# A change to a kernel

A Trainium2 kernel in Tile. Each change is traced through the code before it is run; then its result is given, and at the end why.

## The inputs

From the reference program:

~~~python
D_MODEL = 1024
BATCH = 1
SEQ = 2048
DEPTH = 1
GRID_W = 64
MIX_WIDTH = 2 * D_MODEL
HG_WIDTH = MIX_WIDTH // 2
HG_HEAD_DIM = 128
HG_HEADS = HG_WIDTH // HG_HEAD_DIM
HG_CHUNK = 32
NA_WIDTH = MIX_WIDTH - HG_WIDTH
NA_HEAD_DIM = 64
NA_HEADS = NA_WIDTH // NA_HEAD_DIM
NA_ROWS_MAX = 8
NA_KC = 16
NA_SPAN = 2 * NA_KC
IN_COLS = 5 * HG_WIDTH + 4 * NA_WIDTH
ADA_COLS = 3 * D_MODEL
DEEPNORM_ALPHA = (2 * DEPTH) ** 0.25
DEEPNORM_BETA = (8 * DEPTH) ** -0.25
LN_EPS = 1e-5
RMS_EPS = 1e-6
kernel_name = "hymba_hgrn2_natten_deepnorm_encoder"
_drawn_inputs = setup_inputs
def setup_inputs(seed: int = 0) -> dict:
    key = jax.random.key(seed)
    ks = jax.random.split(key, 12)
    f32 = jnp.float32
    x = jax.random.normal(ks[0], (BATCH, SEQ, D_MODEL), f32)
    c = jax.random.normal(ks[1], (BATCH, D_MODEL), f32)
    ada_w = jax.random.normal(ks[2], (DEPTH, D_MODEL, ADA_COLS), f32) * D_MODEL ** -0.5
    ada_b = jax.random.normal(ks[3], (DEPTH, ADA_COLS), f32) * 0.02
    w_in = jax.random.normal(ks[4], (DEPTH, D_MODEL, IN_COLS), f32) * D_MODEL ** -0.5
    lb_logits = jax.random.normal(ks[5], (2, DEPTH, HG_WIDTH), f32)
    hg_norm_g = 1.0 + 0.02 * jax.random.normal(ks[6], (DEPTH, HG_HEAD_DIM), f32)
    rpb = jax.random.normal(ks[7], (DEPTH, NA_HEADS, 2 * NA_ROWS_MAX - 1, 2 * NA_KC - 1), f32) * 0.1
    w_out = jax.random.normal(ks[8], (DEPTH, MIX_WIDTH, D_MODEL), f32) * (MIX_WIDTH ** -0.5 * DEEPNORM_BETA)
    ln_g = 1.0 + 0.02 * jax.random.normal(ks[9], (DEPTH, D_MODEL), f32)
    ln_b = 0.02 * jax.random.normal(ks[10], (DEPTH, D_MODEL), f32)
    return {"x": x, "c": c, "ada_w": ada_w, "ada_b": ada_b, "w_in": w_in, "lb_logits": lb_logits,
            "hg_norm_g": hg_norm_g, "rpb": rpb, "w_out": w_out, "ln_g": ln_g, "ln_b": ln_b}
def setup_inputs(seed=0):
    import zlib
    import numpy as np
    out = dict(_drawn_inputs(seed))
    spreads = {}
    factors = {'ada_b': 4.584, 'hg_norm_g': 68.912, 'rpb': 62.222, 'ln_g': 22.032, 'ln_b': 23.242}
    for name, (base, spread) in spreads.items():
        noise = np.random.default_rng([zlib.crc32(name.encode()), seed]).standard_normal(out[name].shape)
        drawn = base * np.exp(spread * noise) if base else spread * noise
        out[name] = __import__('jax').numpy.asarray(drawn.astype(out[name].dtype))
    for name, factor in factors.items():
        out[name] = (out[name] * factor).astype(out[name].dtype)
    return out
~~~

## The kernel

This version passes the check below. Parts that the changes do not touch are left out, as marked.

~~~python
import math
from contextlib import ExitStack, contextmanager, nullcontext
from itertools import chain
import concourse.bass as bass
import concourse.tile as tile
from concourse import mybir
from concourse.masks import make_identity
from concourse._compat import with_exitstack
F32 = mybir.dt.float32
F32R = mybir.dt.float32r
U32 = mybir.dt.uint32
AF = mybir.ActivationFunctionType
ALU = mybir.AluOpType
PSUM = bass.MemoryType.PSUM
D = 1024
SEQ = 2048
P = 128
KT = D // P
HALF = 1024
GRP = 512
# ... lines 21 to 26 left out
LN_EPS = 1e-5
PRI = 1500
RMS_EPS = 1e-6
KS = (0, 8, 24, 32)
WR = 4
@with_exitstack
def body(ctx: ExitStack, tc: tile.TileContext, t):
    nc = tc.nc
    dve, act, pool, pe = nc.vector, nc.scalar, nc.gpsimd, nc.tensor
    dma = nc.sync.dma_start
    x, out = t["x"], t["out"]
    cp = ctx.enter_context(tc.tile_pool(name="cp", bufs=1))
    pp = ctx.enter_context(tc.tile_pool(name="pp", bufs=2, space=PSUM))
    main = ctx.enter_context(ExitStack())
    hp = main.enter_context(tc.tile_pool(name="hp", bufs=1))
    wp = main.enter_context(tc.tile_pool(name="wp", bufs=2))
    sh = main.enter_context(tc.tile_pool(name="sh", bufs=2))
    cur = {}
    @contextmanager
    def psum_phase(name, psb, pmap={}):
        with tc.tile_pool(name="p" + name, bufs=1, space=PSUM, reuse_waits="tile") as q:
            cur.update(psum=q, ps=psb, map=pmap)
            yield
    @contextmanager
    def phase(name, bufs, smap={}):
        with tc.tile_pool(name=name, bufs=1, reuse_waits="tile") as p:
            cur.update(pool=p, bufs=bufs, smap=smap)
            yield
    def dram(name, shape, dt=F32):
        if name in t:
            return t[name]
        return nc.dram_tensor(name, shape, dt, kind="Internal").ap()
# ... lines 59 to 61 left out
    c_d = dram("c_d", (D,))
# ... lines 63 to 68 left out
    nv_d = [dram(f"nv{i}", (SEQ, 256)) for i in range(4)]
# ... lines 70 to 78 left out
    def nm(s):
        cnt[0] += 1
        return f"{s}_{cnt[0]}"
    def tl(tag, dt=F32, shape=None):
        if tag in cur["smap"]:
            tag = cur["smap"][tag]
            return sh.tile([P, 512], dt, tag=tag, name=nm(tag), bufs=SH[tag])
        return cur["pool"].tile([P, 512] if shape is None else shape, dt, tag=tag, name=nm(tag), bufs=cur["bufs"].get(tag, 1))
    def short(dt=F32):
        return tl("s", dt)
    def ps(tag="mx"):
        if tag == "pj":
            return pp.tile([P, 512], F32, tag=tag, name=nm("pj"))
        tag = cur["map"].get(tag, tag)
        return cur["psum"].tile([P, 512], F32, tag=tag, name=nm("ps"), bufs=cur["ps"][tag])
    act.preload_act_table_set("natural_log_exp_and_others")
    ident = cp.tile([P, P], F32, name="ident")
    make_identity(nc, ident)
    ones = cp.tile([P, P], F32R, name="ones")
    pool.memset(ones.bitcast(F32), 1.0)
    eps_ln = cp.tile([P, 1], F32, name="eps_ln")
    pool.memset(eps_ln, LN_EPS)
# ... lines 101 to 136 stand in the diff
            mod["h"] = [short(), short()]
            for i in range(2):
                dma(mod["h"][i], c_d[i * 512:(i + 1) * 512].rearrange("(o n) -> o n", o=1).to_broadcast([P, 512]))
        mod[m] = [tl("x"), tl("x")]
        for i in range(2):
            dma(mod[m][i], t["ada_w"][16 + m][:, i * 512:(i + 1) * 512])
    def gate_sum(m):
        at = adab[:, 16 + m:17 + m]
        for i, dst in enumerate((gsum[:, m:m + 1], gatec[:, m:m + 1])):
            w = mod[m][i]
            pinned(dve.tensor_tensor_reduce(w, w, mod["h"][i], scale=1.0, scalar=at, op0=ALU.mult, op1=ALU.add, accum_out=dst))
            at = dst
        if m == KT - 1:
            dma(gate_d.rearrange("m p -> p m"), gatec)
    def rstd_of(dst, var):
        n = dst.shape[1]
        v = cp.tile([P, n], F32, tag=f"rs_v{n}", name=nm("v"), bufs=2)
        dve.tensor_scalar(v, var, 1.0, LN_EPS, op0=ALU.mult, op1=ALU.add)
        l = cp.tile([P, n], F32, tag=f"rs_l{n}", name=nm("l"), bufs=2)
        act.activation(l, v, AF.Ln)
        act.activation(dst, l, AF.Exp, scale=-0.5)
        dve.tensor_mul(l, dst, dst)
        dve.tensor_mul(l, l, v)
        dve.tensor_scalar(l, l, -0.5, 1.5, op0=ALU.mult, op1=ALU.add)
        dve.tensor_mul(dst, dst, l)
    def x_load(g, pre=None):
        xs = []
        for i in range(4):
            xt = [pre if pre and i == 0 else tl("x"), tl("x")]
            r0 = g * GRP + i * P
            for a in range(2):
                dma(xt[a], x[r0:r0 + P, a * 512:(a + 1) * 512])
            xs.append(xt)
        return xs
    def x_stats(xs, pin=lambda x: x):
        mv = cp.tile([P, 4, 2], F32, tag="xmv", name=nm("xmv"), bufs=2)
        for i in range(4):
            x_stat(xs[i], mv[:, i, :], pin)
        return x_rate(mv)
    def x_stat(xt, mv, pin=lambda x: x):
        st = cp.tile([P, 2, 6], F32, tag="bnst", name=nm("bnst"), bufs=4)
        for a in range(2):
            pin(dve.bn_stats(st[:, a, :], xt[a]))
        dve.bn_aggr(mv, st)
    def x_rate(mv):
        r = cp.tile([P, 4], F32, tag="xr", name=nm("xr"), bufs=2)
        rstd_of(r, mv[:, :, 1])
        b = cp.tile([P, 4], F32, tag="xb", name=nm("xb"), bufs=2)
        dve.scalar_tensor_tensor(b, mv[:, :, 0], -1.0, r, op0=ALU.mult, op1=ALU.mult)
        return mv, r, b
    def x_scale(xs, how, a, on_act=2):
        mv, r, b = how
        for i in range(4):
            if i < on_act:
                act.activation(xs[i][a], xs[i][a], AF.Identity, scale=r[:, i:i + 1], bias=b[:, i:i + 1])
            else:
                dve.tensor_scalar(xs[i][a], xs[i][a], mv[:, i, 0:1], r[:, i:i + 1], op0=ALU.subtract, op1=ALU.mult)
    def h_piece(xs, k, hi, lo, early=False):
        pt = ps("hx")
        for i in range(4):
            pe.transpose(pt[:, i * P:(i + 1) * P], xs[i][k // 4][:, (k % 4) * P:(k % 4 + 1) * P], ident)
        tmp = short()
        act.activation(tmp, pt, AF.Identity, scale=scale1[:, k:k + 1], bias=shift[:, k:k + 1])
        if early:
            act.activation(hi, tmp, AF.Copy)
            return lambda: dve.tensor_tensor(lo, tmp, hi, op=ALU.subtract)
        dve.tensor_copy(hi, tmp)
        dve.tensor_tensor(lo, tmp, hi, op=ALU.subtract)
    hts = {}
    def h_alloc():
        for g in range(2):
            for k in range(KT):
                for s in range(2):
                    hts[g, k, s] = hp.tile([P, GRP], F32R, tag=f"h{g}_{k}_{s}", name=nm("h"))
    def load_split(src, nb, alloc=None, pri=PRI, raws=None):
        his, los = [], []
        with tc.high_priority(offset=pri):
            for i in range(nb):
                raw = raws() if raws else wp.tile([P, 512], F32, tag="wraw", name=nm("wr"), bufs=WR)
                dma(raw, src(i))
                if alloc:
                    hi, lo = alloc("wh"), alloc("wl")
                else:
                    hi = wp.tile([P, 512], F32R, tag="whi", name=nm("wh"), bufs=4)
                    lo = wp.tile([P, 512], F32R, tag="wlo", name=nm("wl"), bufs=4)
                act.activation(hi, raw, AF.Copy)
                dve.tensor_tensor(lo, raw, hi, op=ALU.subtract)
                his.append(hi)
                los.append(lo)
        return his, los
    def proj_mm(pz, his, los, g, k):
        wh = his[k // 4][:, (k % 4) * P:(k % 4 + 1) * P]
# ... lines 229 to 237 stand in the diff
                for tp in range(2):
                    for i in range(2):
                        g, o = divmod(((t2 * 2 + tp) * 2 + i) * P, GRP)
                        hh, hl = (hts[g, k, s][:, o:o + P] for s in range(2))
                        for n, (a, b) in enumerate(((hh, wh), (hh, wl), (hl, wh))):
                            pe.matmul(pzs[tp][:, i * 256:(i + 1) * 256], a, b, start=(k == 0 and n == 0 and i == 0), stop=(k == KT - 1 and n == 2), skip_group_check=True)
                if k % 2:
                    if k == KT - 1:
                        for tp, pz in enumerate(pzs):
                            v = tl("vo")
                            with tc.high_priority(offset=PRI):
                                act.activation(v, pz, AF.Copy)
                                r0 = half * HALF + (t2 * 2 + tp) * 256
# ... lines 251 to 257 stand in the diff
    def lower_bounds():
        pinned(dve.tensor_tensor(lbt, lg, lg, op=ALU.subtract))
        act.activation(lbt, lbt, AF.Exp)
        dve.reciprocal(lg, lbt)
        dve.tensor_mul(lbt, lbt, lg)
        dve.tensor_tensor(lbt, lbt, lbt, op=ALU.subtract)
        dve.tensor_scalar(l1m, lbt, -1.0, 1.0, op0=ALU.mult, op1=ALU.add)
        act.activation(l1m, l1m, AF.Ln)
    normg = cp.tile([P, 1], F32, name="normg")
    sfb, pdb, pd_i, msk = [], [], [0], {}
    def hgrn_init():
        p = cur["pool"]
        msk["mskd"] = p.tile([P, 3, 32], F32, tag="mskd", name="mskd")
        dma(msk["mskd"], t["mskd"])
        for i in range(2):
            b = p.tile([P, 2 * P], F32, tag=f"pdb{i}", name=f"pdb{i}")
# ... lines 274 to 277 left out
    def sigmoid(e):
        dve.tensor_scalar_min(e, e, ECAP)
        act.activation(e, e, AF.Ln, bias=1.0)
        act.activation(e, e, AF.Exp, scale=-1.0)
    def rms_out(u, g, o_sb, sg, tok, lag=1):
        sq = tl("t")
        act.activation(sq, o_sb, AF.Square)
# ... lines 285 to 287 left out
        dve.tensor_tensor(sl_, sq, sh_, op=ALU.subtract)
        for _ in range(lag):
            yield
        pss = ps("ss")
        pe.matmul(pss, ones, sh_, start=True, stop=False)
        pe.matmul(pss, ones, sl_, start=False, stop=True)
        r = tl("t")
        act.activation(r, pss, AF.Ln, scale=1.0 / 128.0, bias=eps_rms)
        act.activation(r, r, AF.Exp, scale=-0.5)
        dve.tensor_mul(r, r, o_sb)
        yv = tl("t")
        dve.tensor_tensor(yv, r, sg, op=ALU.mult)
# ... lines 300 to 303 left out
    KUS = 0.68
    def hgrn_dense(u, half, bygroup=False, reload=None, feed=None):
        st = {"e": {}, "q": {}, "v": {}, "sg": {}}
        def out(n, g, pz):
# ... lines 308 to 322 left out
            else:
                with tc.high_priority(offset=PRI):
                    gt = tl("gt")
# ... lines 326 to 329 left out
                sg = tl("sg")
                dve.tensor_tensor(sg, gt, r, op=ALU.mult)
                st["sg"][g] = sg
        for gs in ((0,), (1,)) if bygroup else ((0, 1),):
            for n, c0 in HCOL:
                wv = t["w_in"][(c0 + u * P) // P]
                his, los = feed.take(2) if feed else load_split(lambda i: wv[:, i * 512:(i + 1) * 512], 2)
                for g in gs:
                    pz = ps("pj")
# ... lines 339 to 350 left out
    HTOT = 2 * len(HCOL) * KT * KUS
# ... lines 352 to 492 left out
            po = ps("po")
# ... lines 494 to 542 left out
        for _ in tail:
# ... lines 544 to 546 left out
    def hgrn_tail(u, half, sgs, ubs, decs, qibs, os_, decb_all):
        R = None
# ... lines 549 to 554 left out
        for g in (1, 0):
            po = os_[g]
            pend = []
            for b in range(3, -1, -1):
# ... lines 559 to 568 left out
                R = rn
# ... lines 570 to 593 left out
                po = ps("pc")
# ... lines 595 to 600 left out
        rows = tint.rearrange("a j q r h k -> (a j q) (r h k)").rearrange("(x y) m -> y x m", y=P)
        src = bigt.rearrange("p (o m) -> p o m", o=1).to_broadcast([P, 3, 448])
        pinned(dma(rows[:, :, 0:448], src))
        pinned(dma(rows[:, :, 960:1408], src))
    def bias_rows():
        rp = cp.tile([120, 62], F32, name="rp")
        for hh in range(2):
            src = t["rpb"][0, hh * 15, 0:1]
            pinned(dma(rp[:, hh * 31:hh * 31 + 31], bass.AP(src.tensor, src.offset, [[930, 8], [31, 15], [1, 31]])))
        return rp
    def bias_tables(rp):
        nbt = tl("nb", shape=[P, 3072])
        pool.memset(nbt, BIG)
        def put(j, i0, i1, kc0, dk, s0, ds):
            n = i1 - i0
            o = j * 1024 + i0 * 64 + kc0
            dst = bass.AP(nbt.tensor, nbt[:, o:o + 1].offset, [[nbt.ap[0][0], 120], [64 + dk, n], [32, 2], [1, 16]])
            src = bass.AP(rp.tensor, rp[:, s0:s0 + 1].offset, [list(rp.ap[0]), [ds, n], [31, 2], [1, 16]])
            pinned(dve.tensor_scalar(dst, src, 8.0, None, op0=ALU.mult))
        put(0, 0, 9, 0, 0, 15, -1)
        put(0, 9, 16, 1, 1, 7, 0)
        put(1, 0, 16, 0, 1, 7, 0)
        put(2, 0, 8, 8, 1, 7, 0)
        put(2, 8, 16, 16, 0, 7, -1)
        pinned(dma(nb_d, nbt[0:120]))
    def bias_pair(p):
        src = nb_d[p * 15:(p + 1) * 15].rearrange("r (q m) -> r q m", m=64)
# ... lines 628 to 649 left out
        src, to = nv_d[p2][half * HALF + KS[j], 0:1], nw_d[p2][j, half * (HALF // 2), 0:1]
        paced(dma(flat(to, to.offset, (32 * 256, 16), (1, 32 * 256)), flat(src, src.offset, (GW * 256, 16), (1, 32 * 256))))
    def expand():
        for _ in range(8):
# ... lines 654 to 681 left out
    NCOL = (("q", 5120), ("k", 6144), ("g", 8192))
    NCOL0 = (("k", 6144), ("q", 5120), ("g", 8192))
    def evac(pt):
        raw = tl("raw")
        with tc.high_priority(offset=PRI):
            act.activation(raw, pt, AF.Copy)
        return raw
    class Feed:
# ... lines 690 to 697 left out
                        raw = wp.tile([P, 512], F32, tag="wraw", name=nm("wr"), bufs=WR)
                        dma(raw, wv[:, i * 512:(i + 1) * 512])
                        self.raws[-1].append(raw)
        def split(self, n):
            self.load(n)
            while len(self.tiles) < min(n, len(self.cts)):
                self.tiles.append(([], []))
                for raw in self.raws[len(self.tiles) - 1]:
                    hi = wp.tile([P, 512], F32R, tag="whi", name=nm("wh"), bufs=4)
                    lo = wp.tile([P, 512], F32R, tag="wlo", name=nm("wl"), bufs=4)
                    tc.keep_in_program_order(act.activation(hi, raw, AF.Copy))
                    dve.tensor_tensor(lo, raw, hi, op=ALU.subtract)
                    for x, y in zip(self.tiles[-1], (hi, lo)):
                        x.append(y)
    class Chunks:
        def __init__(self, srcs):
            self.srcs, self.raws, self.tiles, self.taken, self.due = srcs, [], [], 0, []
            self.load(WR)
        def load(self, n):
            while len(self.raws) < min(n, len(self.srcs)):
                with tc.high_priority(offset=PRI):
                    raw = wp.tile([P, 512], F32, tag="wraw", name=nm("wr"), bufs=WR)
                    dma(raw, self.srcs[len(self.raws)])
                    self.raws.append(raw)
        def split(self):
            n = len(self.tiles)
            if n == len(self.srcs):
                return
            raw = self.raws[n]
            hi = wp.tile([P, 512], F32R, tag="whi", name=nm("wh"), bufs=4)
            lo = wp.tile([P, 512], F32R, tag="wlo", name=nm("wl"), bufs=4)
            pinned(act.activation(hi, raw, AF.Copy))
            dve.tensor_tensor(lo, raw, hi, op=ALU.subtract)
            self.tiles.append((hi, lo))
            self.load(n + 1 + WR)
        def free(self, lag=2):
            self.due.append(lag)
        def tick(self):
            self.due = [n - 1 for n in self.due]
            while self.due and self.due[0] <= 0:
                self.due.pop(0)
                self.split()
        def take(self, n):
            self.taken += n
            return Part(self, self.taken - n, 0), Part(self, self.taken - n, 1)
    class Part:
        def __init__(self, feed, at, s):
            self.feed, self.at, self.s = feed, at, s
# ... lines 746 to 752 stand in the diff
            r += [t["w_in"][c // P + u][:, i * 512:(i + 1) * 512] for _, c in NCOL0 for i in range(2)]
        return r + [t["w_in"][c // P][:, i * 512:(i + 1) * 512] for _, c in HCOL for i in range(2)]
    def first_stream(st, feed):
        if st.p % 2 == 0:
            for _ in vproj(t["w_v"][st.p // 2], nv_d[st.p // 2], 0, feed):
                feed.tick()
                yield 2.9
        todo = []
        for n, c in NCOL0:
            his, los = feed.take(2)
            for g in range(2):
                pz = ps("pj")
                for k in range(KT):
                    proj_mm(pz, his, los, g, k)
                    if k == KT - 1:
                        st.raws[n][g] = evac(pz)
                        todo = [(n, g)]
                    if g == 1 and k % 4 == 3:
                        feed.free()
                    feed.tick()
                    if k == 1 and todo:
                        st.piece(*todo.pop())
                    yield KUS
        st.piece(*todo.pop())
    def natten_stream(p, half, feed=None, bygroup=False):
        raws = {n: [None, None] for n, _ in NCOL}
        def gen():
            for gs in ((0,), (1,)) if bygroup else ((0, 1),):
                for n, c in NCOL:
                    if feed:
# ... lines 783 to 786 left out
                        his, los = feed.tiles[i]
                    else:
                        wv = t["w_in"][(c + p * P) // P]
                        his, los = load_split(lambda i: wv[:, i * 512:(i + 1) * 512], 2)
                    for g in gs:
                        pz = ps("pj")
# ... lines 793 to 800 left out
    NLEN = 2 * len(NCOL) * KT * KUS
    VLEN = 8 * 2.9
# ... lines 803 to 808 left out
    KBASE = (0, 4)
    KPIECE = (((0, 8, 0, 0), (8, 12, 1, 0)), ((0, 8, "k0", 0), (8, 12, "k1", 0), (12, 16, 0, 0), (16, 20, 0, 256), (20, 28, 1, 0)))
    keysets = []
    mirrors = []
    class Prep:
# ... lines 814 to 821 left out
        def src(self, n, R):
# ... lines 823 to 870 left out
        def piece(self, n, g):
            if n == "k":
                self.k(g)
                dma(nk_d[self.p][:, 256:768] if g else nk_d[self.p][:, 0:256], self.raws[n][g] if g else self.raws[n][g][:, 256:512])
            elif g:
                dma({"q": nq_d, "g": ng_d}[n][self.p], self.raws[n][g])
            elif n == "q":
                self.q(0)
            else:
                self.gate(0)
# ... lines 881 to 885 left out
    class Natten:
# ... lines 887 to 900 left out
                scs = [ps("sc"), ps("sc")]
# ... lines 902 to 941 left out
        def turned(self, R, ss):
            nch = (TILE[R][1] * 32 + P - 1) // P
            pts = []
            for hh, s in enumerate(ss):
                ptp = ps("pt")
                for c in range(nch):
                    pe.transpose(ptp[:, c * P:(c + 1) * P], s[:, c * P:(c + 1) * P], ident)
                pt = tl("pt")
# ... lines 950 to 958 left out
                self.po[R] = ps("po")
# ... lines 960 to 986 left out
    def natten_woven(st, nxt, pipe, extra=None, finish=False):
# ... lines 988 to 996 left out
        if st.half == 0:
            for i in (0, 2):
# ... lines 999 to 1005 left out
                yield 2
                tasks(i + 1)
            if finish:
                sums(pipe, 0)
                yield 1
            return
        for i in range(0, len(n.order), 2):
            R, js = n.order[i][0], [j for _, j in n.order[i:i + 2]]
            soft = n.scores(R, js)
            pipe.append([n, R, js[0], soft[0]()])
            sums(pipe, 3)
            yield 1
            turn(pipe, 3)
            pipe.append([n, R, js[1], soft[1]()])
            yield 2
            tasks(i)
            turn(pipe, 3)
            yield 1
            tasks(i + 1)
    def turn(pipe, n):
        if len(pipe) >= n:
            m, r, c, ss = pipe[-n]
            pipe[-n][3] = m.turned(r, ss)
    def sums(pipe, keep):
        while len(pipe) > keep:
            m, r, c, pts = pipe.pop(0)
            m.sums(r, c, pts)
    SH = {"e": 8, "q": 4, "vt": 4, "gt": 2, "sg": 4, "bk": 4}
    HPS = ({"tr": 1, "pu": 1, "pa": 1, "pb": 1, "po": 2}, {"ss": "po", "pc": "po"})
    SPS = ({"sc": 2, "pt": 2, "po": 2}, {"hx": "pt"})
# ... lines 1036 to 1042 stand in the diff
    SM0 = {"raw": "e", "Q": "q", "sg": "sg", "e": "e", "q": "q", "vo": "vt", "gt": "gt"}
# ... lines 1044 to 1133 stand in the diff
                st.piece(n, g)
        for _ in range(2):
            feed.free(0)
# ... lines 1137 to 1143 stand in the diff
        pipe, xs = [], {}
        def rows(g):
            xs[g] = x_load(2 + g)
        how = {}
        def stats(g):
            how[g] = x_stats(xs[g], pinned)
        def scale(g, a):
            x_scale(xs[g], how[g], a)
        def piece(g, k):
            a, b = short(F32R), short(F32R)
            h_piece(xs[g], k, a, b)
            dma(hs[k][:, 0, g * GRP:(g + 1) * GRP], a.bitcast(F32))
            dma(hs[k][:, 1, g * GRP:(g + 1) * GRP], b.bitcast(F32))
        slots = {i: [] for i in range(32)}
        slots[0].append((bias_pair, 1))
        for m in range(8):
# ... lines 1160 to 1162 left out
        for g, i in ((0, 10), (1, 21)):
            slots[i].append((rows, g))
            slots[i + 1].append((stats, g))
            slots[i + 2].append((scale, g, 0))
            slots[i + 3].append((scale, g, 1))
            for k in range(KT):
                slots[i + 3 + k].append((piece, g, k))
        for u in range(2, 8):
            slots[4 * u - 6].append((bias_pair, u))
        for w in range(8):
            extra = {i: slots[4 * w + i] for i in range(4)}
            if w < 7:
                nxt = Prep(w + 1, 0, {n: [None, None] for n, _ in NCOL})
                dense, total, steps = first_stream(nxt, feed), NLEN + (0 if w % 2 == 0 else VLEN), 8
            else:
                nxt, dense, total, steps = None, hgrn_dense(0, 0, feed=feed), HTOT, 9
# ... lines 1179 to 1181 left out
    def border_dense(dense):
# ... lines 1183 to 1187 left out
        yield from vstream(1)
# ... lines 1189 to 1195 left out
    def weave(mix, dense, total, steps, last=0, lead=0.0):
        got, done, cum = [], [0.0], 0.0
        def upto(x):
            while done[0] < x and not got:
                try:
                    done[0] += next(dense)
                except StopIteration as e:
                    got.append(e.value)
        share = HTOT / total if last else 1.0
        upto(lead)
        while True:
            try:
                cum += next(mix)
            except StopIteration as e:
                tail = e.value
                break
            upto(lead + (total * share - lead) * cum / steps)
        if last:
            for i, _ in enumerate(tail):
                upto(total * (share + (1 - share) * (i + 1) / last))
        upto(1e9)
# ... lines 1217 to 1227 stand in the diff
                hts[g, k, s] = hp.tile([P, GRP], F32R, tag=f"h{g}_{k}_{s}", name=nm("h"))
                dma(hts[g, k, s].bitcast(F32), hs[k][:, s, g * GRP:(g + 1) * GRP])
    with psum_phase("h", *HPS), phase("h", HB, SMH), tc.manual_schedule(engines={mybir.EngineType.PE}):
        hgrn_init()
        aside.append(wo_prepare())
        aside.append(expand())
        tail = iter(())
        for i in range(16):
            half, u = divmod(i, 8)
            if i < 15:
                nxt = hgrn_dense((i + 1) % 8, (i + 1) // 8, i in (6, 7), reload if i == 6 else None)
                tail, st = weave(hgrn(u, half, st, tail), nxt, HTOT, HSUM, lead=20 * KUS if i == 0 else 0.0)
            else:
                raws, dense = natten_stream(0, 1)
                st0 = Prep(0, 1, raws)
                for n in ("q", "k0", "k1", "g"):
                    st0.fetch(n)
                weave(hgrn(u, half, st, tail), border_dense(dense), BTOT, HSUM, 9)
    wo, parts = {}, {}
    def load_wo(k, n, hi, lo, eng):
        raw = tl("wr")
        dma(raw, t["w_out"][k * P:(k + 1) * P, n * 512:(n + 1) * 512])
        act.activation(hi, raw, AF.Copy)
        eng.tensor_tensor(lo, raw, hi, op=ALU.subtract)
        wo[k, n] = (hi, lo)
    turns = []
    def in_turn(dst, src):
        with ExitStack() as stack:
            for z in turns[-1:] + mirrors[-4:]:
                stack.enter_context(tc.issue_after(z.ins))
            turns.append(pinned(dma(dst, src)))
# ... lines 1259 to 1264 left out
        raw = alloc() if alloc else wp.tile([P, 512], F32, tag="wraw", name=nm("yr"), bufs=WR)
        put(raw.rearrange("p (a b) -> p a b", b=P), yq[q][:, :, tt * P:(tt + 1) * P])
        return raw
    def y_load(tt, q, alloc=None):
        raw = y_raw(tt, q)
        if alloc:
            hi, lo = alloc(), alloc()
        else:
            hi = wp.tile([P, 512], F32R, tag="whi", name=nm("yh"), bufs=4)
            lo = wp.tile([P, 512], F32R, tag="wlo", name=nm("yl"), bufs=4)
        act.activation(hi, raw, AF.Copy)
        pool.tensor_tensor(lo, raw, hi, op=ALU.subtract)
# ... lines 1277 to 1282 left out
    def y_split(*tts, alloc=None):
        for tt in tts:
            for q in range(2):
                if alloc:
                    hi, lo = (tl(z, F32R) for z in alloc)
                else:
                    hi = wp.tile([P, 512], F32R, tag="whi", name=nm("yh"), bufs=4)
                    lo = wp.tile([P, 512], F32R, tag="wlo", name=nm("yl"), bufs=4)
# ... lines 1291 to 1293 left out
    def y_mm(pz, n, q, yhl, i, first, last):
        kk = slice(i * P, (i + 1) * P)
        yh, yl = yhl
        wh, wl = wo[q * 4 + i, n]
# ... lines 1298 to 1306 left out
    def out_stream(tts):
        blocks = [(n, tt) for n in range(2) for tt in tts]
        pz = {}
        def half(b, q, i):
            n, tt = b
            if q == 0 and i == 0:
                pz[b] = ps("pj")
# ... lines 1314 to 1337 left out
        st = cp.tile([P, 2, 6], F32, tag="bnst", name=nm("bnst"), bufs=4)
# ... lines 1339 to 1349 left out
        mv = cp.tile([P, 2], F32, tag="bnmv", name=nm("bnmv"), bufs=4)
# ... lines 1351 to 1358 left out
    NE = 4
# ... lines 1360 to 1363 left out
        st = st0
# ... lines 1365 to 1372 left out
        for _ in range(12):
# ... lines 1374 to 1376 left out
        feed = Feed(cts)
        feed.at = 0
# ... lines 1379 to 1405 left out
        pzs = {}
# ... lines 1407 to 1414 left out
        for src, tag in ((t["ln_g"], "lnc"), (t["ln_b"], "lnc"), (gate_row, "lnd")):
# ... lines 1416 to 1450 left out
    off, low, fw = i // 16 != j // 16, i < 16, i <= j
# ... lines 1452 to 1466 left out
~~~

## The check

Each version is built for the chip and then run in the instruction-level simulator with its race detector on. The run must end, and the outputs must be finite and agree with the reference within bounds. A version can fail by a data race, a semaphore race, a deadlock, NaN or inf, wrong values, a read of memory that it has not written, or a refusal by the build. The simulator fills memory that was never written with NaN and refuses most reads of bytes that still belong to an earlier tile. Tile gives a tile its slot at its first write; tiles of one tag take their slots in the order in which the code first writes them, while other ready work may be reordered; a deadlock over slots is found when the kernel is built.

## Change 1, to the kernel above

~~~diff
--- before.py
+++ after.py
@@ -101,36 +101,17 @@
     eps_rms = cp.tile([P, 1], F32, name="eps_rms")
     pool.memset(eps_rms, RMS_EPS)
     adab = cp.tile([P, 24], F32, name="adab")
-    dma(adab, t["ada_b"])
     adab1 = cp.tile([P, KT], F32, name="adab1")
     shift = cp.tile([P, KT], F32, name="shift")
     scale1 = cp.tile([P, KT], F32, name="scale1")
     gatec = cp.tile([P, KT], F32, name="gatec")
     mod = {}
     def pinned(ins):
-        return tc.keep_in_program_order(ins)
+        return ins if cur.get("manual") else tc.keep_in_program_order(ins)
     def paced(ins):
         mm = next(i for i in reversed(nc.cur_bb.bb.instructions) if i.engine == mybir.EngineType.PE)
         tc.add_manual_dep(ins.ins, mm.name, mybir.DependencyInfo(mybir.DependencyClass.Sync, mybir.DependencyReason.DATA), reason="paced")
         return ins
-    def mod_init():
-        mod["c"] = tl("cb", shape=[P, D])
-        cs = [cp.tile([P, KT], F32, name=f"cs{i}") for i in range(2)]
-        dma(cs[0], t["c"])
-        act.activation(cs[1], cs[0], AF.Exp, scale=-1.0)
-        sigmoid(cs[1])
-        dve.tensor_mul(cs[1], cs[0], cs[1])
-        act.dma_start(c_d.rearrange("(p k) -> p k", k=KT), cs[1])
-        act.dma_start(mod["c"], c_d.rearrange("(o n) -> o n", o=1).to_broadcast([P, D]))
-        dve.tensor_scalar(adab1, adab[:, 8:16], 1.0, 1.0, op0=ALU.mult, op1=ALU.add)
-    def mod_load(k):
-        for j in (k, 8 + k):
-            mod["w", j] = tl("ada", shape=[P, D])
-            dma(mod["w", j], t["ada_w"][j])
-    def mod_sum(k):
-        for j, dst, bias in ((k, shift, adab), (8 + k, scale1, adab1)):
-            w, c = mod["w", j], slice(k, k + 1)
-            pinned(dve.tensor_tensor_reduce(w, w, mod["c"], scale=1.0, scalar=bias[:, c], op0=ALU.mult, op1=ALU.add, accum_out=dst[:, c]))
     gsum = cp.tile([P, KT], F32, name="gsum")
     def gate_load(m):
         if m == 0:
@@ -229,9 +210,9 @@
         wl = los[k // 4][:, (k % 4) * P:(k % 4 + 1) * P]
         for n, (a, b) in enumerate(((wh, hts[g, k, 0]), (wh, hts[g, k, 1]), (wl, hts[g, k, 0]))):
             pe.matmul(pz, a, b, start=(k == 0 and n == 0), stop=(k == KT - 1 and n == 2))
-    def vproj(src, dst, half, feed=None):
-        his, los = feed.take(4) if feed else load_split(lambda i: src[:, i * 512:(i + 1) * 512], 4)
-        for t2 in range(2):
+    def vproj(src, dst, half, feed=None, w=None, t2s=(0, 1)):
+        his, los = w or (feed.take(4) if feed else load_split(lambda i: src[:, i * 512:(i + 1) * 512], 4))
+        for t2 in t2s:
             pzs = [ps("pj"), ps("pj")]
             for k in range(KT):
                 wh, wl = (w[k // 2][:, (k % 2) * 256:(k % 2 + 1) * 256] for w in (his, los))
@@ -251,7 +232,7 @@
                                 dma(dst[r0:r0 + 256].rearrange("(i p) c -> p i c", p=P), v.rearrange("p (i c) -> p i c", c=256))
                     if feed and t2:
                         feed.free(1)
-                    yield None
+                    yield k
     lbt = cp.tile([P, 16], F32, name="lbt")
     l1m = cp.tile([P, 16], F32, name="l1m")
     lg = cp.tile([P, 16], F32, name="lbl")
@@ -746,7 +727,7 @@
         def __getitem__(self, i):
             return self.feed.tiles[self.at + i][self.s]
     def first_srcs():
-        r = [t["w_v"][0][:, i * 512:(i + 1) * 512] for i in range(4)]
+        r = []
         for u in range(1, 8):
             if u % 2 == 0:
                 r += [t["w_v"][u // 2][:, i * 512:(i + 1) * 512] for i in range(4)]
@@ -1036,7 +1017,7 @@
     NPS0 = ({"sp": 4, "po": 1, "hx": 1}, {"sc": "sp", "pt": "sp"})
     NPS = ({"sp": 4, "po": 2}, {"sc": "sp", "pt": "sp"})
     HB = {"c": 3, "qi0": 1, "qi1": 2, "v": 2, "pm": 1, "ub": 1, "Sf": 5, "Sb": 5, "pd": 1, "dec": 4, "decb": 1, "dsuf": 1, "g": 3, "ei": 1, "de": 2, "ke": 1, "kx": 1, "qx": 1, "x": 4, "t": 2, "cl": 3, "rh": 1, "rl": 1}
-    SB_ = {"cb": 1, "ada": 6, "x": 16, "nb": 1}
+    SB_ = {"cb": 1, "ada": 6, "x": 8, "nb": 1}
     NB0 = {"V": 6, "pbuf": 4, "pt": 4, "yv": 1, "bias": 3, "x": 8, "s": 3}
     NB1 = {"V": 6, "pbuf": 5, "pt": 4, "yv": 1, "bias": 3, "Q": 6}
     SMS = {"raw": "e", "s": "sg", "w1": "q", "w2": "vt", "w2l": "gt"}
@@ -1044,90 +1025,224 @@
     SMH = {"e": "e", "q": "q", "vo": "vt", "gt": "gt", "sg": "sg", "raw": "e", "bk": "bk"}
     SM1 = {"px": "gt", "raw": "e", "sg": "sg", "vo": "vt", "bk": "bk", "V2": "q", "wr": "vt"}
     def startup():
-        pre = tl("x")
-        mod_init()
-        xs, how, ws = {0: x_load(0, pre)}, {}, [([], []) for _ in NCOL]
-        mod_load(0)
+        xs = [[tl("x", shape=[P, D]) for _ in range(4)] for _ in range(2)]
+        mv = [cp.tile([P, 4, 2], F32, tag="xmv", name=nm("xmv"), bufs=2) for _ in range(2)]
+        how = [None, None]
+        mod["c"] = tl("cb", shape=[P, D])
+        scratch = tl("nb", shape=[P, 3072])
+        spread, junk = scratch[:, 0:D], scratch[:, D:2 * D]
+        KQG = (1, 0, 2)
         wraw = [[tl("raw"), tl("raw")] for _ in NCOL]
-        def w_load(i, a):
-            dma(wraw[i][a], t["w_in"][NCOL[i][1] // P][:, a * 512:(a + 1) * 512])
-        def w_split(i, a):
+        vraw = [None] * 4
+        ws, vw = [([None, None], [None, None]) for _ in NCOL], ([None] * 4, [None] * 4)
+        rows = {n: [None, None] for n, _ in NCOL}
+        def x_get(g, *tiles):
+            for i in tiles:
+                r0 = g * GRP + i * P
+                dma(xs[g][i], x[r0:r0 + P, :])
+        def ada_get(*js):
+            for j in js:
+                mod["w", j] = tl("ada", shape=[P, D])
+                dma(mod["w", j], t["ada_w"][j])
+        def w_get(a, *blocks):
+            for i in blocks:
+                dma(wraw[i][a], t["w_in"][NCOL[i][1] // P][:, a * 512:(a + 1) * 512])
+        def v_get(i):
+            vraw[i] = wp.tile([P, 512], F32, tag="wraw", name=nm("wr"), bufs=WR)
+            dma(vraw[i], t["w_v"][0][:, i * 512:(i + 1) * 512])
+        def w_high(i, a):
             if i:
-                hi, lo = tl(f"w{i}", F32R), tl("w2l" if i == 2 else "w1", F32R)
+                ws[i][0][a], ws[i][1][a] = tl(f"w{i}", F32R), tl("w2l" if i == 2 else "w1", F32R)
             else:
-                hi = wp.tile([P, 512], F32R, tag="whi", name=nm("wh"), bufs=4)
-                lo = wp.tile([P, 512], F32R, tag="wlo", name=nm("wl"), bufs=4)
-            act.activation(hi, wraw[i][a], AF.Copy)
-            dve.tensor_tensor(lo, wraw[i][a], hi, op=ALU.subtract)
-            ws[i][0].append(hi)
-            ws[i][1].append(lo)
-        for i in range(3):
-            w_load(i, 0)
-        mod_load(1)
-        mod_load(2)
-        how[0] = x_stats(xs[0])
-        x_scale(xs[0], how[0], 0, 4)
-        acc = {(0, 0): ps("pj"), (1, 0): ps("pj"), (2, 0): ps("sc"), (0, 1): ps("sc"), (1, 1): ps("po"), (2, 1): ps("po")}
-        rows = {n: [None, None] for n, _ in NCOL}
-        mv1 = cp.tile([P, 4, 2], F32, tag="xmv", name=nm("xmv"), bufs=2)
-        more = {}
-        def mod_step(k):
-            mod_sum(k)
-            if k + 3 < KT:
-                mod_load(k + 3)
-        def second_x():
-            xs[1] = x_load(1)
-            for i in range(3):
-                w_load(i, 1)
-        def second_stats(*tiles):
+                ws[i][0][a] = wp.tile([P, 512], F32R, tag="whi", name=nm("wh"), bufs=4)
+                ws[i][1][a] = wp.tile([P, 512], F32R, tag="wlo", name=nm("wl"), bufs=4)
+            act.activation(ws[i][0][a], wraw[i][a], AF.Copy)
+        def w_low(i, a, eng=pool):
+            eng.tensor_tensor(ws[i][1][a], wraw[i][a], ws[i][0][a], op=ALU.subtract)
+        def v_high(i):
+            if i < 2:
+                vw[0][i] = wp.tile([P, 512], F32R, tag="whi", name=nm("wh"), bufs=4)
+                vw[1][i] = wp.tile([P, 512], F32R, tag="wlo", name=nm("wl"), bufs=4)
+            else:
+                vw[0][i], vw[1][i] = tl("bk", F32R), tl("bk", F32R)
+            act.activation(vw[0][i], vraw[i], AF.Copy)
+        def v_low(i):
+            pool.tensor_tensor(vw[1][i], vraw[i], vw[0][i], op=ALU.subtract)
+        def mod_half(j, k):
+            dst, bias = (scale1, adab1) if j else (shift, adab)
+            w, c = mod["w", 8 * j + k], slice(k, k + 1)
+            dve.tensor_tensor_reduce(w, w, mod["c"], scale=1.0, scalar=bias[:, c], op0=ALU.mult, op1=ALU.add, accum_out=dst[:, c])
+        def stat_dve(g, i):
+            x_stat((xs[g][i][:, 0:512], xs[g][i][:, 512:D]), mv[g][:, i, :])
+        def stat_act(g, i):
+            s = cp.tile([P, 3], F32, tag="xsum", name=nm("xsum"), bufs=3)
+            act.activation(junk, xs[g][i], AF.Identity, accum_out=s[:, 0:1])
+            act.activation(s[:, 1:2], s[:, 0:1], AF.Copy, scale=-1.0 / D)
+            act.activation(mv[g][:, i, 0:1], s[:, 0:1], AF.Copy, scale=1.0 / D)
+            act.activation(junk, xs[g][i], AF.Square, bias=s[:, 1:2], accum_out=s[:, 2:3])
+            act.activation(mv[g][:, i, 1:2], s[:, 2:3], AF.Copy, scale=1.0 / D)
+        def rate(g, between=()):
+            r = cp.tile([P, 4], F32, tag="xr", name=nm("xr"), bufs=2)
+            v = cp.tile([P, 4], F32, tag="rs_v4", name=nm("v"), bufs=2)
+            l = cp.tile([P, 4], F32, tag="rs_l4", name=nm("l"), bufs=2)
+            dve.tensor_scalar(v, mv[g][:, :, 1], 1.0, LN_EPS, op0=ALU.mult, op1=ALU.add)
+            act.activation(l, v, AF.Ln)
+            act.activation(r, l, AF.Exp, scale=-0.5)
+            for f, *a in between:
+                f(*a)
+            dve.tensor_mul(l, r, r)
+            dve.tensor_mul(l, l, v)
+            dve.tensor_scalar(l, l, -0.5, 1.5, op0=ALU.mult, op1=ALU.add)
+            dve.tensor_mul(r, r, l)
+            b = cp.tile([P, 4], F32, tag="xb", name=nm("xb"), bufs=2)
+            dve.scalar_tensor_tensor(b, mv[g][:, :, 0], -1.0, r, op0=ALU.mult, op1=ALU.mult)
+            how[g] = r, b
+        def scale_act(g, lo, hi, tiles=(0, 1, 2, 3)):
+            r, b = how[g]
             for i in tiles:
-                x_stat(xs[1][i], mv1[:, i, :])
-            if 3 in tiles:
-                how[1] = x_rate(mv1)
-                x_scale(xs[1], how[1], 0, 4)
-        def head(g, k):
-            return h_piece(xs[g], k, hts[g, k, 0], hts[g, k, 1], True)
-        def split_second():
-            for i in range(3):
-                w_split(i, 1)
+                z = xs[g][i][:, lo:hi]
+                act.activation(z, z, AF.Identity, scale=r[:, i:i + 1], bias=b[:, i:i + 1])
+        def scale_dve(g, lo, hi, tiles):
+            for i in tiles:
+                z = xs[g][i][:, lo:hi]
+                dve.tensor_scalar(z, z, mv[g][:, i, 0:1], how[g][0][:, i:i + 1], op0=ALU.subtract, op1=ALU.mult)
+        def turn_x(g, k):
+            pt = ps("hx")
+            for i in range(4):
+                pe.transpose(pt[:, i * P:(i + 1) * P], xs[g][i][:, k * P:(k + 1) * P], ident)
+            return pt
+        tmps = {}
+        def high(g, k, pt):
+            tmps[g, k] = short()
+            act.activation(hts[g, k, 0], pt, AF.Identity, scale=scale1[:, k:k + 1], bias=shift[:, k:k + 1])
+            act.activation(tmps[g, k], pt, AF.Identity, scale=scale1[:, k:k + 1], bias=shift[:, k:k + 1])
+        def low(g, k, eng):
+            eng.tensor_tensor(hts[g, k, 1], tmps[g, k], hts[g, k, 0], op=ALU.subtract)
+        def dense(acc, g, k):
+            for n, (s, z) in enumerate(((0, 0), (1, 0), (0, 1))):
+                for i in KQG:
+                    pe.matmul(acc[i], ws[i][s][k // 4][:, (k % 4) * P:(k % 4 + 1) * P], hts[g, k, z], start=(k == 0 and n == 0), stop=(k == KT - 1 and n == 2))
+        def values(pzs, k):
+            vh, vl = (w[k // 2][:, (k % 2) * 256:(k % 2 + 1) * 256] for w in vw)
+            hh, hl = hts[0, k, 0], hts[0, k, 1]
+            for part in (((hh, vh), (hh, vl)), ((hl, vh),)):
+                for o in range(4):
+                    for a, w in part:
+                        pe.matmul(pzs[o // 2][:, o % 2 * 256:(o % 2 + 1) * 256], a[:, o * P:(o + 1) * P], w,
+                                  start=(k == 0 and o % 2 == 0 and w is vh and a is hh), stop=(k == KT - 1 and a is hl), skip_group_check=True)
+        cs = [cp.tile([P, KT], F32, name=f"cs{i}") for i in range(2)]
+        dma(cs[0], t["c"])
+        x_get(0, 0, 1)
+        dma(adab, t["ada_b"])
+        x_get(0, 2, 3)
+        ada_get(0)
+        w_get(0, 1)
+        ada_get(8)
+        w_get(0, 0, 2)
+        ada_get(1, 9)
+        v_get(0)
+        ada_get(2, 10)
+        v_get(1)
+        act.activation(cs[1], cs[0], AF.Exp, scale=-1.0)
+        sigmoid(cs[1])
+        dve.tensor_mul(cs[1], cs[0], cs[1])
+        pool.tensor_tensor(spread.rearrange("p (q k) -> p q k", k=KT), ident.rearrange("p (q o) -> p q o", o=1).to_broadcast([P, P, KT]),
+                           cs[1].rearrange("p (o k) -> p o k", o=1).to_broadcast([P, P, KT]), op=ALU.mult)
+        stat_dve(0, 0)
+        stat_act(0, 1)
+        dve.tensor_scalar(adab1, adab[:, 8:16], 1.0, 1.0, op0=ALU.mult, op1=ALU.add)
+        for a in range(2):
+            pc = ps("sc")
+            pe.matmul(pc, ones.bitcast(F32), spread[:, a * 512:(a + 1) * 512], start=True, stop=True)
+            act.activation(mod["c"][:, a * 512:(a + 1) * 512], pc, AF.Copy)
+        stat_dve(0, 2)
+        stat_dve(0, 3)
+        warm = ps("po")
+        for i in range(20):
+            pe.transpose(warm[:, 0:P], xs[0][3][:, 0:P], ident)
+        rate(0, [(mod_half, 0, 0)])
+        w_high(1, 0)
+        w_low(1, 0)
+        scale_act(0, 0, P)
+        mod_half(1, 0)
+        w_high(0, 0)
+        w_low(0, 0)
+        w_high(2, 0)
+        pt = turn_x(0, 0)
+        high(0, 0, pt)
+        w_low(2, 0, dve)
+        mod_half(0, 1)
+        low(0, 0, dve)
+        mod_half(1, 1)
+        scale_act(0, P, 2 * P)
+        v_high(0)
+        v_low(0)
         def asks():
-            more["feed"] = Chunks(first_srcs())
-            more["rp"] = bias_rows()
+            dma(c_d.rearrange("(p k) -> p k", k=KT), cs[1])
+            got["feed"] = Chunks(first_srcs())
+            got["rp"] = bias_rows()
             bias_fill()
             dma(lg, t["lb_logits"])
             dma(normg, t["hg_norm_g"])
         def tables():
-            bias_tables(more["rp"])
+            bias_tables(got["rp"])
             bias_pair(0)
-        order = [(0, 0), (0, 1), (0, 2), (0, 3), (1, 0), (1, 1), (0, 4), (1, 2), (1, 3), (0, 5), (1, 4), (0, 6), (1, 5), (0, 7), (1, 6), (1, 7)]
-        ahead = {(0, 0): [(mod_step, 1)], (0, 1): [(mod_step, 2)], (0, 2): [(mod_step, 3), (second_stats, 0)], (0, 3): [(second_stats, 1, 2, 3)],
-                 (1, 0): [(split_second,)], (1, 1): [(mod_step, 4), (x_scale, xs[0], how[0], 1, 4)], (1, 2): [(mod_step, 5)],
-                 (0, 5): [(mod_step, 6)], (0, 6): [(mod_step, 7)]}
-        after = {(1, 1): [(lambda: x_scale(xs[1], how[1], 1, 4),)], (1, 3): [(asks,)], (0, 6): [(tables,)], (0, 7): [(lambda: more["feed"].split(),)], (1, 6): [(lambda: more["feed"].split(),)]}
-        def piece(g, k):
-            low = head(g, k)
-            for f, *a in ahead.get((g, k), []):
+        got = {}
+        loads = {0: [(w_get, 1, 1, 0, 2), (v_get, 2), (ada_get, 3, 11)], 1: [(ada_get, 4, 12), (x_get, 1, 0, 1)], 2: [(ada_get, 5, 13), (v_get, 3), (ada_get, 6, 14)],
+                 3: [(x_get, 1, 2, 3), (ada_get, 7, 15)]}
+        first = {1: [(scale_act, 0, 2 * P, 4 * P)], 3: [(scale_act, 0, 512, D, (2, 3))], 6: [(scale_act, 1, 0, P)], 7: [(scale_act, 1, P, 512)]}
+        last = {1: [(v_high, 1), (v_low, 1)],
+                2: [(scale_dve, 0, 512, D, (0, 1)), (w_high, 1, 1), (w_low, 1, 1), (w_high, 0, 1), (w_low, 0, 1)],
+                3: [(w_high, 2, 1), (w_low, 2, 1), (v_high, 2), (v_low, 2)],
+                4: [(stat_act, 1, 0)], 5: [(v_high, 3), (v_low, 3), (stat_act, 1, 1), (stat_dve, 1, 2), (stat_dve, 1, 3), (rate, 1)]}
+        def run(jobs):
+            for f, *a in jobs:
                 f(*a)
-            low()
-        mod_step(0)
-        second_x()
-        w_split(0, 0)
-        piece(0, 0)
-        w_split(1, 0)
-        w_split(2, 0)
-        for n, (g, k) in enumerate(order):
-            if n + 1 < len(order):
-                piece(*order[n + 1])
-            for f, *a in after.get((g, k), []):
-                f(*a)
-            for i in range(3):
-                proj_mm(acc[i, g], *ws[i], g, k)
-        for gg in range(2):
-            for i in range(3):
-                rows[NCOL[i][0]][gg] = evac(acc[i, gg])
-        feed = more["feed"]
-        return rows, feed
-    def first_half(raws, feed):
+        acc, pzs = {1: ps("pj"), 0: ps("pj"), 2: ps("sc")}, [ps("po"), ps("po")]
+        for k in range(KT):
+            run(loads.get(k, []))
+            if k + 2 < KT:
+                mod_half(0, k + 2)
+                mod_half(1, k + 2)
+            run(first.get(k, []))
+            dense(acc, 0, k)
+            if k < KT - 1:
+                pt = turn_x(0, k + 1)
+                high(0, k + 1, pt)
+                low(0, k + 1, pool)
+                run(last.get(k, []))
+                values(pzs, k)
+        pt = turn_x(1, 0)
+        rows["k"][0] = evac(acc[1])
+        high(1, 0, pt)
+        for i, n in ((0, "q"), (2, "g")):
+            rows[n][0] = tl("raw")
+            dve.tensor_copy(rows[n][0], acc[i])
+        low(1, 0, dve)
+        values(pzs, KT - 1)
+        acc = {1: ps("sc"), 0: ps("pj"), 2: ps("pj")}
+        for k in range(KT):
+            if k < KT - 1:
+                pt = turn_x(1, k + 1)
+                high(1, k + 1, pt)
+                low(1, k + 1, dve)
+            if k == 0:
+                scale_dve(1, 512, D, (0, 1, 2, 3))
+                for tp in range(2):
+                    v = tl("vo")
+                    if tp:
+                        act.activation(v, pzs[tp], AF.Copy)
+                    else:
+                        dve.tensor_copy(v, pzs[tp])
+                    dma(nv_d[0][tp * 256:(tp + 1) * 256].rearrange("(i p) c -> p i c", p=P), v.rearrange("p (i c) -> p i c", c=256))
+                asks()
+            if k == 3:
+                tables()
+            dense(acc, 1, k)
+        for i, n in ((1, "k"), (0, "q"), (2, "g")):
+            rows[n][1] = evac(acc[i])
+        return rows, got["feed"], vw
+    def first_half(raws, feed, vw):
         st = Prep(0, 0, raws)
         for n, _ in NCOL0:
             for g in range(2):
@@ -1137,7 +1252,9 @@
         feed.tick()
         for j in (0, 1, 3):
             st.table("top", j)
-        for _ in vproj(t["w_v"][0], nv_d[0], 0, feed):
+        for k in vproj(None, nv_d[0], 0, None, vw, (1,)):
+            if k < 4:
+                feed.free(1)
             feed.tick()
         for c in range(3):
             st.v(c)
@@ -1217,11 +1334,13 @@
         return tail, got[0]
     h_alloc()
     with tc.manual_schedule(engines={mybir.EngineType.PE}):
-        with psum_phase("st", *SPS), phase("st", SB_, SMS), tc.manual_schedule(engines={getattr(mybir.EngineType, e) for e in ("PE", "SP", "Activation", "DVE")}):
-            raws, feed = startup()
+        with psum_phase("st", *SPS), phase("st", SB_, SMS), tc.manual_schedule(engines={getattr(mybir.EngineType, e) for e in ("PE", "SP", "Activation", "DVE", "Pool")}):
+            cur["manual"] = True
+            raws, feed, vw = startup()
+            cur["manual"] = False
         with psum_phase("n0", *NPS0), phase("n0", NB0, SM0):
             natten_init(4, 0)
-            st = first_half(raws, feed)
+            st = first_half(raws, feed, vw)
     def reload(g):
         for k in range(KT):
             for s in range(2):
~~~

### Trace

1. The diff in order.
- `dma(adab, ...)` moves into startup. `pinned` returns its instruction unchanged while `cur["manual"]` is set. `mod_init`, `mod_load` and `mod_sum` go.
- `vproj` takes `w` and `t2s`, and yields `k`.
- `first_srcs` starts empty, without the four w_v[0] chunks.
- `SB_` has x 8 (tiles are now [P, 1024]), ada 6, cb 1, nb 1.
- `startup` is rewritten. It touches tags x, cb, nb, raw, w1, w2, w2l, bk, vo, s, ada, whi, wlo and wraw, and PSUM tags pj, sc, po and hx.
- `first_half` takes `vw` and runs only t2 = 1.
- The manual schedule adds Pool.

2. PSUM. `SPS` gives sc 2, pt 2, po 2, with hx mapped to pt, and pp gives pj 2. That is 8 banks. Two `pc` tiles use sc, then acc[2] is the third sc tile and waits for the ACT copy of the first `pc`, which precedes it. `warm` takes one po; `pzs` takes the other and then warm's slot, free after the 20 transposes. The second acc takes sc, pj, pj. The second sc slot is free after its `pc` copy. The pj slots wait on `rows["k"][0] = evac(acc[1])` on ACT and the DVE copy for q, both issued before those matmuls and fed only by finished sums. No cycle here.

3. Does the in-order SP queue block on ada slots? Six tiles (0, 8, 1, 9, 2, 10) are loaded before the loop. At k=0 `ada_get, 3, 11` needs tiles 0 and 8 freed by `mod_half(0, 0)` and `mod_half(1, 0)`, both issued earlier on DVE with inputs loaded earlier. At k=1, 4 and 12 need 1 and 9, read by `mod_half(0, 1)` and `mod_half(1, 1)`, also earlier. At k=2, 5 and 13 need 2 and 10, consumed at k=0; 6 and 14 need 3 and 11, consumed at k=1. At k=3, 7 and 15 need 4 and 12, consumed at k=2. The queue advances.

4. New names: who writes `mod["c"]`? `spread[p, q*8+k]` is ident[p,q] times cs[1][p,k]. A matmul with all-ones sums the partitions, so each row holds c at column q*8+k, the order that `c_d.rearrange("(p k) -> p k")` also stores. Columns 0 to 511 and 512 to 1023 are both copied out. `junk` is columns 1024 to 2047, disjoint from `spread`. Pool reads SBUF only. The values agree.

5. `got` is assigned after the `asks` definition but before its call at k == 0 of the second loop, so the closure finds it. In `vproj` the comprehension's `w` is local to it. Both resolve.

6. Slots of the weight tiles. `tl` consults `cur["smap"]`, which for phase "st" is `SMS = {"raw": "e", "s": "sg", "w1": "q", "w2": "vt", "w2l": "gt"}`.
- w1: hi and lo for a = 0, 1 make 4 tiles on q, which has 4.
- w2: 2 on vt of 4. w2l: 2 on gt of 2.
- whi and wlo: block 0 takes 2 of each, `v_high(0)` and `v_high(1)` take 2 more, filling 4 of 4.
- raw: six on e of 8, then rows k and q make 8; the ninth (g) reuses the first wraw, already split.
These fit.

7. `v_high(2)` and `v_high(3)` take the other branch: `vw[0][i], vw[1][i] = tl("bk", F32R), tl("bk", F32R)`. Where do those four tiles go? `SH` holds "bk": 4, but `tl` reaches `sh` only if the tag is a key of the phase's map. `SMS` has no "bk" key; SMH and SM1 do. So the call falls to `cur["pool"].tile(..., tag="bk", bufs=cur["bufs"].get("bk", 1))`. `SB_ = {"cb": 1, "ada": 6, "x": 8, "nb": 1}` has no "bk", so bufs is 1. Four tiles share one slot.

8. Follow the slot. After `dense` at k = 3, `last[3]` runs `w_high(2,1)`, `w_low(2,1)`, `v_high(2)`, `v_low(2)`.
- `act.activation(vw[0][2], vraw[2], AF.Copy)` is the first write of the first bk tile and takes the only slot.
- `pool.tensor_tensor(vw[1][2], vraw[2], vw[0][2], op=ALU.subtract)` is the first write of the second bk tile. It needs the slot released by vw[0][2].
- vw[0][2] is read by this very instruction, then by `values(pzs, 4)` and `values(pzs, 5)` (k // 2 = 2), and again in `vproj(None, nv_d[0], 0, None, vw, (1,))`.
So the release depends on the subtract and the subtract depends on the release. No reordering helps, since the two tiles are the output and an input of one instruction.

9. Could "bk" be put into the map elsewhere? The printed `phase` stores `smap` as passed, and `phase("st", SB_, SMS)` passes it directly. Left-out lines in step 7's neighbourhood do not include `SMS`, `SB_` or `tl`, all printed. The slot count stands at 1.

10. Other places. `tl("vo")` is also outside SMS, with 1 slot. The two v tiles are in series: written, stored by DMA, then rewritten, so that passes. The second user of "nb" is `bias_tables` at k == 3 of the second loop, after the last `junk` use (`stat_act(1, 1)` in `last[5]` of the first loop); it also passes. The `x` tag has 8 tiles and 8 slots.

11. The bk tiles are also read after the phase "st" pool closes, in `first_half`. That would be a tile of a closed pool read later. Whether the builder objects at the read, before it schedules slots, is not shown. The slot cycle exists whatever the answer.

12. SBUF cost. x falls from 16 tiles of 2 KiB to 8 of 4 KiB, the same 32 KiB; bk and vo add 2 KiB each with one slot. The growth is small and the total cannot be formed from printed lines.

13. Weighing. The slot cycle at `v_low(2)` is certain on every schedule and needs no data-dependent event. The closed-pool read comes later in the code. The forecast is a deadlock over the single "bk" slot, found when the kernel is built.

Verdict before the run: it deadlocks (chance of passing: 4 in 100).

### Result

The version deadlocked.

~~~text
DeadlockException: Deadlock detected!
Tile bk_114_457 (needed by I-459, InstTensorTensor from kernel.py::1070) is waiting for a slot of tag 'bk' of pool 'st' (bufs=1); all of that tag's slots are held by bk_113_456.
If the tiles on a line above must be live at the same time, raise bufs= for their tag or give some of them another tag.
  line 1582, in kernel: with tile.TileContext(nc, schedule_with_timeline_sim=True) as tc:
~~~

## Trying a fix

Steps 7 and 8 found this: bk_113_456 is vw[0][2], holding the one "bk" slot of pool st, and bk_114_457 is vw[1][2], first written by I-459, the subtract in v_low(2). SMS must map "bk" to the shared four slots; "vo" lacks an entry likewise.

~~~diff
--- before.py
+++ after.py
@@ -1021,5 +1021,5 @@
     NB0 = {"V": 6, "pbuf": 4, "pt": 4, "yv": 1, "bias": 3, "x": 8, "s": 3}
     NB1 = {"V": 6, "pbuf": 5, "pt": 4, "yv": 1, "bias": 3, "Q": 6}
-    SMS = {"raw": "e", "s": "sg", "w1": "q", "w2": "vt", "w2l": "gt"}
+    SMS = {"raw": "e", "s": "sg", "w1": "q", "w2": "vt", "w2l": "gt", "bk": "bk", "vo": "vt"}
     SM0 = {"raw": "e", "Q": "q", "sg": "sg", "e": "e", "q": "q", "vo": "vt", "gt": "gt"}
     SMH = {"e": "e", "q": "q", "vo": "vt", "gt": "gt", "sg": "sg", "raw": "e", "bk": "bk"}
~~~

The four bk tiles take four slots of sh, a pool that stays open through first_half, so the later reads of vw are covered too. On vt, two w2 tiles and two vo tiles make four of four. Pool st loses both extra 2 KiB tags and sh does not grow. The remaining risk is a second fault behind this one, in the hand-ordered queues or in left-out lines; the printed orders show no cycle. Chance of passing: 77 in 100.

The patched version passed the check.

The run confirms that the mapping clears the deadlock, and no second fault shows; it was not run on a chip. The patch cures the fault for the check and gives up nothing of the change. The `"vo": "vt"` entry was not tested alone, so its need is not proven. Adding `"bk": 4` to `SB_` would also supply the slots, but in a pool that closes before `first_half` reads `vw`.

## Why change 1 failed

The deciding rule joins the code's default of one slot for an unlisted tag with Tile's slot assignment at first write: an instruction cannot first write a tile whose only slot is held by a tile that it reads. Before the change, phase "st" took no bk tile. The first w_v chunks came through `feed.take(4)`, in `whi` and `wlo` slots of `wp`, which outlives the phase.

On a chip. The build stops while the instructions are being ordered, so no program exists and nothing reaches a chip.

The trace in hindsight. Steps 7 and 8 decided the case and hold. The recounts that hold are those of step 2 (8 banks), step 3 (six ada slots), step 6 (q 4 of 4) and, in step 12, x at 32 KiB both ways.

Step 11 named bk tiles read after pool `st` closes. That read was not run: the build stopped. The patched version does not have it, since bk lives in `sh`. Step 9 rested on printed lines only. The passing run supports the tile routing but does not test step 10's `vo` with one slot, because the patched version also sends `vo` to `vt`.

To carry over. When a change takes a tag in a phase that did not use it before, look it up in that phase's own map and buffer table, note the default slot count and the pool's lifetime, and compare with the tiles live together, above all where one instruction reads one tile of the tag and first writes another.
